# A change to a kernel

A Trainium2 kernel in Tile. Each change is traced through the code before it is run; then its result is given, and at the end why.

## The inputs

From the reference program:

~~~python
D_MODEL = 1024
BATCH = 1
SEQ = 1024
DEPTH = 1
HEAD_DIM = 64
MIX_WIDTH = D_MODEL
SB_WIDTH = MIX_WIDTH // 2
SB_HEADS = SB_WIDTH // HEAD_DIM
DF_V_DIM = 2 * HEAD_DIM
DF_WIDTH = MIX_WIDTH - SB_WIDTH
DF_HEADS = DF_WIDTH // DF_V_DIM
DF_QK_WIDTH = DF_HEADS * 2 * HEAD_DIM
IN_PROJ_WIDTH = 3 * SB_WIDTH + 2 * DF_QK_WIDTH + DF_WIDTH
SCALE = HEAD_DIM ** -0.5
Q_BLOCK = 128
ALIBI_SLOPES = tuple(2.0 ** (-8.0 * (h + 1) / DF_HEADS) for h in range(DF_HEADS))
N_GROUPS = 4
EXPERTS_PER_GROUP = 4
N_EXPERTS = N_GROUPS * EXPERTS_PER_GROUP
TOP_K_IN_GROUP = 2
D_EXPERT = D_MODEL // 2
PLE_DIM = 256
NORM_EPS = 1e-6
kernel_name = 'hymba_stickbreak_diffattn_hmoe_ple'
_drawn_inputs = setup_inputs
def setup_inputs(seed: int = 0) -> dict:
    key = jax.random.key(seed)
    ks = jax.random.split(key, 23)
    f32 = jnp.float32
    def nrm(k, shape, scale):
        return jax.random.normal(k, shape, f32) * scale
    def gain(k, shape):
        return 1.0 + 0.02 * jax.random.normal(k, shape, f32)
    return {
        'x': nrm(ks[0], (BATCH, SEQ, D_MODEL), 1.0),
        'p': nrm(ks[1], (DEPTH, BATCH, SEQ, PLE_DIM), 1.0),
        'g_mix': gain(ks[2], (DEPTH, D_MODEL)),
        'w_in': nrm(ks[3], (DEPTH, D_MODEL, IN_PROJ_WIDTH), D_MODEL ** -0.5),
        'lambda_q1': nrm(ks[4], (DEPTH, HEAD_DIM), 0.1),
        'lambda_k1': nrm(ks[5], (DEPTH, HEAD_DIM), 0.1),
        'lambda_q2': nrm(ks[6], (DEPTH, HEAD_DIM), 0.1),
        'lambda_k2': nrm(ks[7], (DEPTH, HEAD_DIM), 0.1),
        'g_sb_out': gain(ks[8], (DEPTH, SB_WIDTH)),
        'g_df_out': gain(ks[9], (DEPTH, DF_V_DIM)),
        'w_out': nrm(ks[10], (DEPTH, MIX_WIDTH, D_MODEL), MIX_WIDTH ** -0.5),
        'g_ffn': gain(ks[11], (DEPTH, D_MODEL)),
        'w_router_group': nrm(ks[12], (DEPTH, D_MODEL, N_GROUPS), D_MODEL ** -0.5),
        'b_router_group': nrm(ks[13], (DEPTH, N_GROUPS), 0.01),
        'w_router_expert': nrm(ks[14], (DEPTH, D_MODEL, N_EXPERTS), D_MODEL ** -0.5),
        'b_router_expert': nrm(ks[15], (DEPTH, N_EXPERTS), 0.01),
        'w_expert_gate': nrm(ks[16], (DEPTH, N_EXPERTS, D_MODEL, D_EXPERT), D_MODEL ** -0.5),
        'w_expert_up': nrm(ks[17], (DEPTH, N_EXPERTS, D_MODEL, D_EXPERT), D_MODEL ** -0.5),
        'w_expert_down': nrm(ks[18], (DEPTH, N_EXPERTS, D_EXPERT, D_MODEL), D_EXPERT ** -0.5),
        'g_ple': gain(ks[19], (DEPTH, D_MODEL)),
        'w_ple_gate': nrm(ks[20], (DEPTH, D_MODEL, D_MODEL), D_MODEL ** -0.5),
        'w_ple_proj': nrm(ks[21], (DEPTH, PLE_DIM, D_MODEL), PLE_DIM ** -0.5),
        'g_final': gain(ks[22], (D_MODEL,)),
    }
def setup_inputs(seed=0):
    import zlib
    import numpy as np
    out = dict(_drawn_inputs(seed))
    spreads = {}
    factors = {'lambda_q2': 3.162,
     'g_sb_out': 3.092,
     'g_df_out': 3.678,
     'g_ffn': 2.993,
     'b_router_group': 5.89,
     'b_router_expert': 8.0,
     'g_ple': 8.0,
     'g_final': 2.828}
    for name, (base, spread) in spreads.items():
        noise = np.random.default_rng([zlib.crc32(name.encode()), seed]).standard_normal(out[name].shape)
        drawn = base * np.exp(spread * noise) if base else spread * noise
        out[name] = __import__('jax').numpy.asarray(drawn.astype(out[name].dtype))
    for name, factor in factors.items():
        out[name] = (out[name] * factor).astype(out[name].dtype)
    return out
~~~

## The kernel

This version passes the check below. Parts that the changes do not touch are left out, as marked.

~~~python
import math
from contextlib import ExitStack
import concourse.bass as bass
import concourse.tile as tile
from concourse import mybir
FT = mybir.dt.float32
FR = mybir.dt.float32r
BF = mybir.dt.bfloat16
I32 = mybir.dt.int32
AF = mybir.ActivationFunctionType
OP = mybir.AluOpType
AX = mybir.AxisListType.X
PSUM = bass.MemoryType.PSUM
DRAM = bass.MemoryType.DRAM
D = 1024
S = 1024
NB = S // 128
NC = D // 128
EPS = 1e-6
NEG = -1e30
NE = 16
FE = 512
CAP = 192
TROWS = 1152 * NE
def bcast(ap, n):
    return bass.AP(tensor=ap.tensor, offset=ap.offset, ap=[[0, 128], [1, n]])
class Ctx:
    pass
def scatter(k, out, idx, src, before):
    i = k.nc.gpsimd.indirect_dma_start(out=out, out_offset=bass.IndirectOffsetOnAxis(ap=idx, axis=0),
                                       in_=src, in_offset=None)
    for o in before:
        k.tc.declare_no_dep(i.ins, o.ins, reason="other rows")
    before.append(i)
def split(nc, hi, lo, src):
    nc.scalar.activation(hi, src, AF.Copy)
    nc.vector.tensor_tensor(lo, src, hi.bitcast(FT), OP.subtract)
def rstd_of(nc, pool, ss, n, shape, tag):
    v = pool.tile(shape, FT, name="rs_v", tag=tag + "v")
    i = pool.tile(shape, I32, name="rs_i", tag=tag + "i")
    y = pool.tile(shape, FT, name="rs_y", tag=tag + "y")
    t = pool.tile(shape, FT, name="rs_t", tag=tag + "t")
# ... lines 43 to 54 left out
def rmsnorm_rows(nc, pool, out, x, g, junk, tag):
    ss = pool.tile([128, 1], FT, name="ss", tag=tag + "ss")
    nc.scalar.activation(junk, x, AF.Square, accum_out=ss)
    r = rstd_of(nc, pool, ss, D, [128, 1], tag)
    nc.vector.scalar_tensor_tensor(out, x, r, g, op0=OP.mult, op1=OP.mult)
def consts(k, ctx):
    nc, tc = k.nc, k.tc
    pool = ctx.enter_context(tc.tile_pool(name="consts", bufs=1))
    k.cp = pool
    ji = pool.tile([128, 128], I32, name="ji")
    nc.gpsimd.iota(ji, pattern=[[1, 128]], base=0, channel_multiplier=-1)
    k.ident = pool.tile([128, 128], FT, name="ident")
    nc.vector.tensor_scalar(k.ident, ji, 0.0, None, op0=OP.is_equal)
    k.identb = pool.tile([128, 128], BF, name="identb")
    nc.vector.tensor_copy(k.identb, k.ident)
    k.maskb = pool.tile([128, 128], BF, name="maskb")
    nc.vector.tensor_scalar(k.maskb, ji, 0.0, NEG, op0=OP.is_ge, op1=OP.mult)
    k.ones = pool.tile([128, 1], FT, name="ones")
    nc.vector.memset(k.ones, 1.0)
    lq = pool.tile([1, 4, 64], FT, name="lq")
    for i, a in enumerate((k.lambda_q1, k.lambda_k1, k.lambda_q2, k.lambda_k2)):
        nc.sync.dma_start(lq[:, i, :], a)
    lp = pool.tile([1, 2, 64], FT, name="lp")
    ls = pool.tile([1, 2], FT, name="ls")
# ... lines 79 to 82 left out
    lam = pool.tile([1, 1], FT, name="lam1")
    nc.vector.scalar_tensor_tensor(lam, ls[:, 1:2], -k.lam0, ls[:, 0:1], op0=OP.add, op1=OP.subtract)
    k.neglam = pool.tile([128, 1], FT, name="neglam")
    nc.gpsimd.partition_broadcast(k.neglam, lam, channels=128)
def norm_block(k, pa, pp, g, b):
    nc = k.nc
    xt = pa.tile([128, D], FT, name="xt", bufs=3)
# ... lines 90 to 92 left out
    ht = pa.tile([128, D], FT, name="ht", bufs=2)
    rmsnorm_rows(nc, pa, ht, xt, g, ht, "a")
    half, q0 = b // 4, (b % 4) * 128
    for c in range(0, NC, 4):
        ps = pp.tile([128, 4, 128], FT, name="tpa")
# ... lines 98 to 100 left out
def load_w(k, col, eng=None):
    nc = k.nc
    raw = k.wp.tile([128, NC, 128], FT, name="wraw", bufs=2)
    nc.sync.dma_start(raw, k.w_in[0, :, col:col + 128].rearrange("(c p) n -> p c n", p=128))
    hi = k.wp.tile([128, NC, 128], FR, name="whi", bufs=2)
    lo = k.wp.tile([128, NC, 128], FR, name="wlo", bufs=2)
    nc.scalar.activation(hi, raw, AF.Copy)
    (eng or nc.vector).tensor_tensor(lo, raw, hi.bitcast(FT), OP.subtract)
    return hi, lo
def group_items(k, W, spans, evac):
    nc = k.nc
    items = []
    for s0, s1 in spans:
# ... lines 114 to 116 left out
        def mm(c0, s0=s0, s1=s1, half=half, o=o, n=n, st=st):
            if c0 == 0:
                st["ps"] = k.pmm.tile([128, 512], FT, name="mm", bufs=2)
# ... lines 120 to 131 left out
HALVES = ((0, 512), (512, 1024))
QUARTERS = ((0, 256), (256, 512), (512, 768), (768, 1024))
ROWS2 = ((0, 64), (64, 128))
def evac_k(k, P):
    nc = k.nc
    def f(s0, s1, ps):
        s = slice(s0, s1)
        for i, (a, b) in enumerate(ROWS2):
            oa, ob = ROWS2[1 - i]
            nc.scalar.activation(P.K[i][a:b, s], ps[a:b], AF.Copy)
            nc.vector.tensor_tensor(P.K[i][oa:ob, s], ps[a:b], P.K[i][a:b, s].bitcast(FT), OP.subtract)
    return f
def evac_q(k, P, scale):
    nc = k.nc
    def f(s0, s1, ps):
        s = slice(s0, s1)
        for i, (a, b) in enumerate(ROWS2):
            oa, ob = ROWS2[1 - i]
            nc.scalar.activation(P.Qh[i][a:b, s], ps[a:b], AF.Copy, scale=scale)
            nc.vector.scalar_tensor_tensor(P.Ql[i][a:b, s], ps[a:b], scale, P.Qh[i][a:b, s].bitcast(FT),
                                           op0=OP.mult, op1=OP.subtract)
            nc.gpsimd.dma_start(P.Qh[i][oa:ob, s], P.Qh[i][a:b, s])
            nc.gpsimd.dma_start(P.Ql[i][oa:ob, s], P.Ql[i][a:b, s])
    return f
def evac_v(k, P):
    nc = k.nc
    def f(s0, s1, ps):
        n = (s1 - s0) // 128
        b0 = s0 // 128
        vt = k.wk.tile([128, 512], FT, name="vt", bufs=1)
        nc.scalar.activation(vt[:, :n * 128], ps, AF.Copy)
        pt = k.pmm.tile([128, 4, 128], FT, name="mm", bufs=2)
        def turn():
            for j in range(n):
                nc.tensor.transpose(pt[:, j, :], vt[:, j * 128:(j + 1) * 128], k.ident)
            with k.tc.high_priority(offset=k.boost):
                if P.df:
                    split(nc, P.V[:, 0, b0:b0 + n, :], P.V[:, 1, b0:b0 + n, :], pt[:, :n])
                else:
                    p4 = pt.rearrange("p j (h d) -> p j h d", h=2)
                    for h in range(2):
                        split(nc, P.V[:, h, b0:b0 + n, 0:64], P.V[:, h, b0:b0 + n, 64:128], p4[:, :n, h, :])
        P.turns.append(turn)
    return f
def pair(k, p):
    P = Ctx()
# ... lines 178 to 190 left out
def alloc_pair(k, P, pool):
    P.K = [pool.tile([128, S], FR, name=f"K{i}") for i in range(2)]
    P.Qh = [pool.tile([128, S], FR, name=f"Qh{i}") for i in range(2)]
    P.Ql = [pool.tile([128, S], FR, name=f"Ql{i}") for i in range(2)]
    P.V = pool.tile([128, 2, NB, 128], FR, name="V")
def weights_item(k, P, i, eng=None):
    def f():
        P.W[i] = load_w(k, P.cols[i], eng)
    return (0.0, f)
def value_projection(k, P):
    g = group_items(k, lambda: P.W[2], HALVES, evac_v(k, P))
    turn = (0.45, lambda: P.turns.pop(0)())
    return g[:4] + [turn], g[4:] + [turn]
def key_query_projection(k, P):
    items = group_items(k, lambda: P.W[0], HALVES, evac_k(k, P))
    items.append(weights_item(k, P, 2))
    return items + group_items(k, lambda: P.W[1], HALVES, evac_q(k, P, P.qscale))
def chunks_of(n):
    if n <= 512:
        return [(0, n)]
    w = (n // 128 + 1) // 2 * 128
    return [(0, n - w), (n - w, n)]
def scores(k, P, c, i, c0, c1, mask):
    nc = k.nc
    z = k.pz.tile([128, 512], FT, name="z", bufs=3)
    w = c1 - c0
    wm = max(w, 256)
    q = slice(i * 128, (i + 1) * 128)
    nc.tensor.matmul(z[:, :wm], P.Qh[c][:, q], P.K[c][:, c0:c0 + wm], start=True, stop=False)
    nc.tensor.matmul(z[:, :wm], P.Ql[c][:, q], P.K[c][:, c0:c0 + wm], start=False, stop=not mask)
    if mask:
        nc.tensor.matmul(z[:, w - 128:w], k.identb, k.maskb, start=False, stop=True)
    return z[:, :w]
def turn_rows(k, pr, rows, g, W):
    nc = k.nc
    ps = k.ptp.tile([128, 2, 2, 128], FT, name="tp", bufs=2)
    hi = k.wt.tile([128, 2, 2, 128], FR, name="wth")
    lo = k.wt.tile([128, 2, 2, 128], FR, name="wtl")
# ... lines 229 to 233 left out
    with k.tc.high_priority(offset=k.boost):
# ... lines 235 to 242 left out
def sb_row_items(k, P, h, i, out):
# ... lines 244 to 248 left out
    for c0, c1 in reversed(ch):
        def f(c0=c0, c1=c1):
            if c1 == n:
                st["b"] = k.rows.tile([128, S], FT, name="row")
                st["k"] = k.rows.tile([128, S], FT, name="keep", bufs=2)
            beta, keep = st["b"], st["k"]
            z = scores(k, P, h, i, c0, c1, c1 == n)
            nc.scalar.activation(keep[:, c0:c1], z, AF.Sigmoid, scale=-1.0)
            nc.scalar.activation(beta[:, c0:c1], z, AF.Sigmoid)
            if c0 == 0:
                a = keep[:, :n][:, ::-1]
                nc.vector.tensor_tensor_scan(a, a, k.zeros.to_broadcast([128, n]), 1.0, op0=OP.mult, op1=OP.add)
                nc.vector.tensor_tensor(beta[:, :n - 1], beta[:, :n - 1], keep[:, 1:n], OP.mult)
                out.append(beta)
        items.append(((c1 - c0) / 512 * 0.43, f))
    return items
def df_row_items(k, P, i, out):
# ... lines 266 to 271 left out
    for c in range(2):
        st = {}
        for x, (c0, c1) in enumerate(ch):
            def f(c=c, x=x, c0=c0, c1=c1, st=st):
                if x == 0:
                    st["row"] = (k.rows.tile([128, S], FT, name="keep", bufs=2) if c
                                 else k.rows.tile([128, S], FT, name="row"))
                    st["m"] = k.wk.tile([128, 4], FT, name="dfm", bufs=6)
                row, m = st["row"], st["m"]
                z = scores(k, P, c, i, c0, c1, False)
                nc.vector.tensor_tensor_reduce(row[:, c0:c1], z, k.dist[:, off + c0:off + c1], scale=1.0,
                                               scalar=-3e38, op0=OP.add, op1=OP.max, accum_out=m[:, x:x + 1])
                if x < len(ch) - 1:
                    return
                if len(ch) == 2:
                    nc.vector.tensor_tensor(m[:, 0:1], m[:, 0:1], m[:, 1:2], OP.max)
                nc.vector.tensor_scalar(m[:, 2:3], m[:, 0:1], -P.slope, None, op0=OP.mult)
                nc.scalar.activation(row[:, :n], row[:, :n], AF.Exp, scale=P.slope, bias=m[:, 2:3],
                                     accum_out=m[:, 3:4])
                r = k.wk.tile([128, 1], FT, name="dfr", bufs=6)
                nc.vector.reciprocal(r, m[:, 3:4])
                if c == 1:
                    nc.vector.tensor_tensor(r, r, k.neglam, OP.mult)
                es.append(row)
                rs.append(r)
                if c == 0:
                    nc.scalar.activation(row[:, :n], row[:, :n], AF.Copy, scale=r)
                else:
                    nc.vector.scalar_tensor_tensor(es[0][:, :n], row[:, :n], r, es[0][:, :n],
                                                   op0=OP.mult, op1=OP.add)
                    out.append(es[0])
            items.append(((c1 - c0) / 512 * 0.43, f))
    return items
def attend_items(k, P):
# ... lines 306 to 317 left out
    OT = {}
    def value_items(pr, h, rows):
        W = {}
        st = {}
        nj = 2 * pr + 2
        def turn(g):
            turn_rows(k, pr, rows, g, W)
        def value(g):
            if g == 0:
                st["po"] = k.ppv.tile([128, 256], FT, name="pv", bufs=1)
# ... lines 328 to 340 left out
            if h == 0:
                OT[pr] = k.wk.tile([128, 256], FT, name="ot", bufs=3)
            ot = OT[pr]
            with k.tc.high_priority(offset=k.boost):
                if P.df:
                    nc.scalar.activation(ot, po, AF.Copy)
                else:
                    (a, b), (oa, ob) = ROWS2[h], ROWS2[1 - h]
                    t = k.wk.tile([128, 256], FT, name="ofold", bufs=2)
# ... lines 350 to 352 left out
        T = [(0.43, lambda g=g: turn(g)) for g in range(pr + 1)]
        V = [(np * 0.107, lambda g=g: value(g)) for g in range(pr + 1)]
# ... lines 355 to 390 left out
def finish_o(k, ot, P, pr):
# ... lines 392 to 394 left out
    if P.df or P.ch:
        sq = k.wk.tile([128, 256], FT, name="sq", bufs=2)
# ... lines 397 to 405 left out
    ps = k.pz.tile([128, 512], FT, name="z", bufs=3)
    nc.tensor.matmul(ps[0:1, :256], k.ones, sq, start=True, stop=True)
    rw = k.wk.tile([1, 256], FT, name="rw", bufs=2)
    nc.scalar.activation(rw, ps[0:1, :256], AF.Copy)
    nc.sync.dma_start(k.ss_d[max(P.ch - 3, 0):max(P.ch - 3, 0) + 1, q], rw)
def distances(k):
    nc = k.nc
    k.dist = k.ac.tile([128, S], FT, name="sums")
    nc.gpsimd.iota(k.dist, pattern=[[1, S]], base=-(S - 128), channel_multiplier=-1,
                   allow_small_or_imprecise_dtypes=True)
    big = k.rows.tile([128, S], FT, name="row")
    nc.vector.tensor_scalar(big, k.dist, 0.0, NEG, op0=OP.is_gt, op1=OP.mult)
    nc.vector.tensor_tensor(k.dist, k.dist, big, OP.add)
def phase_attention(k):
# ... lines 420 to 423 left out
    hp = k.right.enter_context(tc.tile_pool(name="hT", bufs=1, side="right"))
    k.hT = [[hp.tile([128, NC, 512], FR, name=f"hT{h}{x}") for x in range(2)] for h in range(2)]
    k.wp = k.right.enter_context(tc.tile_pool(name="wp", bufs=2, side="right"))
    k.pmm = k.right.enter_context(tc.tile_pool(name="pmm", bufs=2, space=PSUM, side="right"))
    Ps = [pair(k, p) for p in range(8)]
    with tc.tile_pool(name="pa", bufs=2) as pa, tc.tile_pool(name="pap", bufs=4, space=PSUM) as pp:
        g = pa.tile([128, D], FT, name="gmix", bufs=1)
# ... lines 431 to 435 left out
    pool = lambda name, bufs, **kw: st.enter_context(
        tc.tile_pool(name=name, bufs=bufs, reuse_waits="tile", **kw))
# ... lines 438 to 443 left out
    qk.append(qk0.enter_context(tc.tile_pool(name="qk0", bufs=1, reuse_waits="tile")))
# ... lines 445 to 447 left out
    k.zeros = c1.tile([128, 1], FT, name="zeros")
    nc.gpsimd.memset(k.zeros, 0.0)
    k.sums = c1.tile([128, S], FT, name="sums")
    P = Ps[0]
# ... lines 452 to 459 left out
    for p in range(8):
        P = Ps[p]
# ... lines 462 to 486 left out
class OutPhase:
    def __init__(self, k):
# ... lines 489 to 491 left out
        pool = lambda name, bufs, **kw: self.st.enter_context(
            tc.tile_pool(name=name, bufs=bufs, reuse_waits="tile", side="right", **kw))
# ... lines 494 to 496 left out
        k.py = pool("py", 2, space=PSUM)
        self.gn = gn = wk.tile([128, NC], FT, name="gn", bufs=1)
# ... lines 499 to 502 left out
        self.gf = wk.tile([128, D], FT, name="gffn", bufs=1)
# ... lines 504 to 508 left out
    def bank(self, tag):
        k = self.k
        shape = [128, 512]
        if k.shared:
            return (k.pz.tile(shape, FT, name="z", bufs=3) if tag == "sm"
                    else k.ptp.tile(shape, FT, name="tp", bufs=2))
        return self.pb.tile(shape, FT, name="d" + tag, bufs=2)
    def own_banks(self):
        self.pb = self.st.enter_context(self.k.tc.tile_pool(name="db", bufs=2, space=PSUM, reuse_waits="tile"))
    def weights(self):
        k, nc = self.k, self.k.nc
        self.whi, self.wlo = [], []
        for c in range(NC):
            raw = self.wk.tile([128, D], FT, name="woraw", bufs=1)
            nc.sync.dma_start(raw, k.w_out[0, c * 128:(c + 1) * 128, :])
            self.whi.append(self.wo.tile([128, D], FR, name=f"woh{c}"))
            self.wlo.append(self.wo.tile([128, D], FR, name=f"wol{c}"))
            nc.scalar.activation(self.whi[c], raw, AF.Copy)
            nc.gpsimd.tensor_tensor(self.wlo[c], raw, self.whi[c].bitcast(FT), OP.subtract)
    def scales(self, qt):
        k, nc, wk = self.k, self.k.nc, self.wk
        ms = wk.tile([128, 2, 5], FT, name="ssn")
        with nc.allow_non_contiguous_dma(reason="rows to columns"):
            for bb in range(2):
                b = 2 * qt + bb
                nc.sync.dma_start(ms[:, bb, :], k.ss_d[:, b * 128:(b + 1) * 128].rearrange("c p -> p c"))
        nc.vector.tensor_scalar(ms[:, :, 0], ms[:, :, 0], 0.25, None, op0=OP.mult)
        self.rs[qt] = rstd_of(nc, wk, ms, 128, [128, 2, 5], "o")
    def normed(self, b):
# ... lines 538 to 541 left out
        raw = wk.tile([128, NC, 128], FT, name="oraw", bufs=2)
# ... lines 543 to 554 left out
        oh = wk.tile([128, NC, 128], FR, name="onh")
        ol = wk.tile([128, NC, 128], FR, name="onl")
        split(nc, oh, ol, raw)
        self.O[b] = oh, ol
    def proj_items(self, b):
        k, nc = self.k, self.k.nc
        st = {}
        def mm(hf, c0):
            oh, ol = self.O[b]
            f = slice(hf * 512, (hf + 1) * 512)
            if hf == 0 and c0 == 0:
                self.X1[b] = xt = self.wk.tile([128, D], FT, name="xt2", bufs=2)
                nc.sync.dma_start(xt, k.x[0, b * 128:(b + 1) * 128, :])
            if c0 == 0:
                st["ps"] = k.py.tile([128, 512], FT, name="y")
# ... lines 570 to 579 left out
    def items(self, b):
        pre = []
        if b == 0:
            pre.append((0.5, lambda: self.normed(0)))
        p = self.proj_items(b)
        if b + 1 < NB:
            p.insert(1, (0.5, lambda: self.normed(b + 1)))
        if b:
            p.insert(5, (2.7, lambda: self.tail(b - 1)))
        return pre + p
    def tail(self, b):
        k, nc, wk = self.k, self.k.nc, self.wk
        h2 = wk.tile([128, D], FT, name="h2", bufs=1)
        rmsnorm_rows(nc, wk, h2, self.X1[b], self.gf, h2, "d")
        nc.sync.dma_start(k.h2_d[b * 128:(b + 1) * 128, :], h2)
        hT = wk.tile([128, NC, 128], FT, name="h2T", bufs=1)
        for c in range(0, NC, 4):
            tp = self.bank("t")
            for j in range(4):
                nc.tensor.transpose(tp[:, j * 128:(j + 1) * 128], h2[:, (c + j) * 128:(c + j + 1) * 128], k.ident)
            nc.scalar.activation(hT[:, c:c + 4, :], tp.rearrange("p (c q) -> p c q", c=4), AF.Copy)
        lg = self.bank("sm")
        for c in range(NC):
            nc.tensor.matmul(lg[0:20, 0:128], k.wr[:, c, :], hT[:, c, :], start=(c == 0), stop=(c == NC - 1))
        lt = wk.tile([20, 128], FT, name="lt", bufs=1)
        nc.vector.tensor_copy(lt, lg[0:20, 0:128])
        lp = self.bank("sm")
        nc.tensor.transpose(lp[:, 0:20], lt, k.ident[0:20, 0:20])
        route(k, b, lp)
def route_consts(k):
    nc = k.nc
    p = k.cp
    k.wr = k.rt.tile([128, NC, 20], FT, name="wr", bufs=1)
    with nc.allow_non_contiguous_dma(reason="router weights"):
        nc.sync.dma_start(k.wr[:, :, 0:4], k.w_router_group[0].rearrange("(c p) n -> p c n", p=128))
        nc.sync.dma_start(k.wr[:, :, 4:20], k.w_router_expert[0].rearrange("(c p) n -> p c n", p=128))
    k.br = k.rt.tile([128, 20], FT, name="br", bufs=1)
    nc.sync.dma_start(k.br[:, 0:4], bcast(k.b_router_group, 4))
    nc.sync.dma_start(k.br[:, 4:20], bcast(k.b_router_expert, 16))
    io = k.rt.tile([128, 16], FT, name="io", bufs=1)
    nc.gpsimd.iota(io, pattern=[[1, 16]], base=0, channel_multiplier=0, allow_small_or_imprecise_dtypes=True)
    k.io = io
    k.wt16 = k.rt.tile([128, 16], FT, name="wt16", bufs=1)
    nc.vector.tensor_scalar(k.wt16, io, -1.0, 16.0, op0=OP.mult, op1=OP.add)
    k.acum = k.rt.tile([128, 16], BF, name="acum", bufs=1)
    nc.vector.memset(k.acum, 0.0)
    k.tri = k.rt.tile([128, 128], BF, name="tri", bufs=1)
    k.onesb = k.rt.tile([128, 128], BF, name="onesb", bufs=1)
    ji = k.rt.tile([128, 128], I32, name="ji2", bufs=1)
# ... lines 629 to 631 left out
    k.tok = k.rt.tile([128, 2, NB], I32, name="tok", bufs=1)
    nc.gpsimd.iota(k.tok, pattern=[[S, 2], [128, NB]], base=0, channel_multiplier=1)
def pick(k, sc, m, n, wts):
    nc, rt = k.nc, k.rt
    v = rt.tile([128, n], FT, name="pk_v", bufs=3)
    vm = rt.tile([128, 1], FT, name="pk_m", bufs=6)
    oh = rt.tile([128, n], FT, name="pk_o", bufs=6)
    nc.vector.scalar_tensor_tensor(v, sc, m, wts, op0=OP.is_equal, op1=OP.mult)
    nc.vector.reduce_max(vm, v, axis=AX)
    nc.vector.tensor_scalar(oh, v, vm, None, op0=OP.is_equal)
    return oh, vm
def route(k, b, lp):
    nc, rt = k.nc, k.rt
    col = lambda nm: rt.tile([128, 1], FT, name=nm, bufs=2)
    L = rt.tile([128, 20], FT, name="L")
    nc.vector.tensor_tensor(L, lp[:, 0:20], k.br, OP.add)
    G, E = L[:, 0:4], L[:, 4:20]
# ... lines 649 to 651 left out
    eg = rt.tile([128, 4], FT, name="eg")
# ... lines 653 to 656 left out
    pen = rt.tile([128, 4], FT, name="pen")
    nc.vector.tensor_scalar(pen, og, 1.0, 1e30, op0=OP.subtract, op1=OP.mult)
    Lm = rt.tile([128, 16], FT, name="Lm")
    nc.vector.tensor_tensor(Lm.rearrange("p (g e) -> p g e", g=4), E.rearrange("p (g e) -> p g e", g=4),
# ... lines 661 to 664 left out
    L2 = rt.tile([128, 16], FT, name="L2")
# ... lines 666 to 668 left out
    d, e21, den = col("dd"), col("e21"), col("den")
    nc.vector.tensor_tensor(d, m2, m1, OP.subtract)
    nc.scalar.activation(e21, d, AF.Exp)
    nc.vector.tensor_scalar(den, e21, 1.0, None, op0=OP.add)
# ... lines 673 to 675 left out
    A = rt.tile([128, 16], BF, name="A")
# ... lines 677 to 681 left out
    for i, (o, v) in enumerate(((o1, v1), (o2, v2))):
        j16 = rt.tile([128, 16], FT, name="j16")
        r = col("rk")
        nc.vector.scalar_tensor_tensor(j16, rk[:, 0:16], 16.0, o, op0=OP.mult, op1=OP.mult, accum_out=r)
        sl = rt.tile([128, 1], I32, name="slot", bufs=4)
        nc.vector.scalar_tensor_tensor(sl, r, 16.0, v, op0=OP.add, op1=OP.subtract)
        scatter(k, k.table, sl[:, 0:1], k.tok[:, i, b:b + 1], k.table_writes)
def route_tail(k):
    nc, rt, cp = k.nc, k.rt, k.cp
    k.put = cp.tile([128, NE], I32, name="put")
    nc.sync.dma_start(k.put, k.table[0:128 * NE, :].rearrange("(r e) o -> r (e o)", e=NE))
    k.puto = cp.tile([CAP - 128, NE], I32, name="puto")
    nc.sync.dma_start(k.puto, k.table[128 * NE:CAP * NE, :].rearrange("(r e) o -> r (e o)", e=NE))
    k.idxo = cp.tile([128, NE // 2], I32, name="idxo")
    k.idx = cp.tile([128, NE], I32, name="idx")
    ov = k.table[128 * NE:CAP * NE, :].rearrange("(r e t) o -> r e (t o)", e=NE // 2, t=2)
    with nc.allow_non_contiguous_dma(reason="token ids"):
        for t in range(2):
            nc.sync.dma_start(k.idxo[64 * t:64 * t + 64, :], ov[:, :, t])
    nc.vector.tensor_scalar(k.idx, k.put, S - 1, None, op0=OP.bitwise_and)
    nc.vector.tensor_scalar(k.idxo, k.idxo, S - 1, None, op0=OP.bitwise_and)
    cnt = k.bank("sm")
    nc.tensor.matmul(cnt[:, 0:16], k.onesb, k.acum, start=True, stop=True)
    n = rt.tile([128, 16], FT, name="cn_n", bufs=1)
    nc.vector.tensor_copy(n, cnt[:, 0:16])
    thr = rt.tile([128, 7], FT, name="cn_t", bufs=1)
    nc.gpsimd.iota(thr, pattern=[[128, 7]], base=CAP, channel_multiplier=0, allow_small_or_imprecise_dtypes=True)
    cmp = rt.tile([128, 16, 7], FT, name="cn_c", bufs=1)
    nc.vector.tensor_tensor(cmp, n[:, :, None].to_broadcast([128, 16, 7]),
                            thr[:, None, :].to_broadcast([128, 16, 7]), OP.is_gt)
    c = rt.tile([128, 16], FT, name="cn_x", bufs=1)
    nc.vector.reduce_sum(c, cmp, axis=AX)
    ce = rt.tile([128, 16], FT, name="cn_e", bufs=1)
    z = rt.tile([128, 1], FT, name="cn_z", bufs=1)
    nc.vector.memset(z, 0.0)
    nc.vector.tensor_tensor_scan(ce, c, z.to_broadcast([128, 16]), 0.0, op0=OP.add, op1=OP.add)
    M = rt.tile([128, 16, 16], FT, name="cn_m", bufs=1)
    nc.vector.tensor_tensor(M, ce[:, None, :].to_broadcast([128, 16, 16]),
                            k.io[:, :, None].to_broadcast([128, 16, 16]), OP.is_le)
    k.ek = cp.tile([128, 16], FT, name="ek")
    nc.vector.reduce_sum(k.ek, M, axis=AX)
    nc.vector.tensor_tensor(M, M, c[:, None, :].to_broadcast([128, 16, 16]), OP.mult)
    cs = rt.tile([128, 16], FT, name="cn_s", bufs=1)
    nc.vector.reduce_sum(cs, M, axis=AX)
    pid = rt.tile([128, 1], FT, name="cn_p", bufs=1)
    nc.gpsimd.iota(pid, pattern=[[1, 1]], base=CAP, channel_multiplier=1, allow_small_or_imprecise_dtypes=True)
    sk = rt.tile([128, 16], FT, name="cn_k", bufs=1)
    nc.vector.tensor_tensor(sk, k.io, cs, OP.subtract)
    nc.vector.tensor_scalar(sk, sk, 128.0, pid, op0=OP.mult, op1=OP.add)
    k.sk = cp.tile([128, 16], I32, name="sk")
    nc.vector.scalar_tensor_tensor(k.sk, sk, 16.0, k.ek, op0=OP.mult, op1=OP.add)
    k.nk = cp.tile([1, 1], I32, name="nk")
    nc.vector.tensor_copy(k.nk, ce[0:1, 15:16])
def phase_ple(k):
    nc = k.nc
    pl = k.ppp
    wh, wl = pl.tile([128, 2, D], FR, name="plh"), pl.tile([128, 2, D], FR, name="pll")
    for c in range(2):
        raw = pl.tile([128, D], FT, name="plraw", bufs=2)
        nc.sync.dma_start(raw, k.w_ple_proj[0, c * 128:(c + 1) * 128, :])
        split(nc, wh[:, c], wl[:, c], raw)
    for b in range(NB):
        pt = pl.tile([128, 256], FT, name="pin", bufs=2)
        nc.sync.dma_start(pt, k.p[0, 0, b * 128:(b + 1) * 128, :])
        tp = k.bank("t").rearrange("p (c q) -> p c q", c=4)
        for j in range(2):
            nc.tensor.transpose(tp[:, j, :], pt[:, j * 128:(j + 1) * 128], k.ident)
        ph, pw = (pl.tile([128, 2, 128], FR, name=n, bufs=2) for n in ("pTh", "pTl"))
        split(nc, ph, pw, tp[:, 0:2])
        o = pl.tile([128, D], FT, name="ppo", bufs=2)
        for hf in range(2):
            f = slice(hf * 512, (hf + 1) * 512)
            ps = k.py.tile([128, 512], FT, name="y")
            for c in range(2):
                nc.tensor.matmul(ps, ph[:, c], wh[:, c, f], start=(c == 0), stop=False)
                nc.tensor.matmul(ps, ph[:, c], wl[:, c, f], start=False, stop=False)
                nc.tensor.matmul(ps, pw[:, c], wh[:, c, f], start=False, stop=(c == 1))
            nc.scalar.activation(o[:, f], ps, AF.Copy)
        nc.sync.dma_start(k.pp_d[b * 128:(b + 1) * 128, :], o)
class Moe:
    def __init__(self, k):
        self.k, self.st = k, ExitStack()
        self.wp = self.pool("mw", 2, side="right")
        self.xp = self.pool("mx", 2, side="right")
        self.pt = self.pool("mtp", 2, space=PSUM, side="right")
        self.XT, self.W, self.Wd = {}, {}, {}
    def pool(self, name, bufs, **kw):
        return self.st.enter_context(self.k.tc.tile_pool(name=name, bufs=bufs, reuse_waits="tile", **kw))
    def banks(self):
        self.pgu = self.pool("mgu", 2, space=PSUM)
        self.py = self.pool("mpy", 1, space=PSUM)
    def fetch(self, idx):
        k = self.k
        xr = self.xp.tile([128, D], FT, name="xr", bufs=3)
        k.nc.gpsimd.indirect_dma_start(out=xr, out_offset=None, in_=k.h2_d,
                                       in_offset=bass.IndirectOffsetOnAxis(ap=idx, axis=0))
        return xr
    def tokens(self, xr, places):
        k, nc = self.k, self.k.nc
        for c in range(0, NC, 4):
            tp = self.pt.tile([128, 4, 128], FT, name="mt")
            for j in range(4):
                nc.tensor.transpose(tp[:, j, :], xr[:, (c + j) * 128:(c + j + 1) * 128], k.ident)
            for e, lo, n, p0 in places:
                hi, bl = self.XT[e]
                s = (slice(None), slice(c, c + 4), slice(lo, lo + n))
                src = tp[:, :, p0:p0 + n]
                with k.tc.high_priority(offset=150):
                    nc.scalar.activation(hi[s], src, AF.Copy)
                    nc.vector.tensor_tensor(bl[s], src, hi[s].bitcast(FT), OP.subtract)
    def new_x(self, e):
        self.XT[e] = (self.xp.tile([128, NC, CAP], FR, name="xh", bufs=2),
                      self.xp.tile([128, NC, CAP], BF, name="xbl", bufs=2))
    def prepare(self, e):
        k = self.k
        if e % 2 == 0:
            self.new_x(e)
            self.new_x(e + 1)
            self.tokens(self.fetch(k.idxo[:, e // 2:e // 2 + 1]), [(e, 128, 64, 0), (e + 1, 128, 64, 64)])
        self.tokens(self.fetch(k.idx[:, e:e + 1]), [(e, 0, 128, 0)])
    def weights(self, i):
        k, nc, wp = self.k, self.k.nc, self.wp
        e, f = divmod(i, 4)
        W = []
        for w, nm in ((k.w_expert_gate, "g"), (k.w_expert_up, "u")):
            raw = wp.tile([128, NC, 128], FT, name="mraw" + nm)
            nc.sync.dma_start(raw, w[0, e, :, f * 128:(f + 1) * 128].rearrange("(c p) n -> p c n", p=128))
            hi = wp.tile([128, NC, 128], FR, name="mhi" + nm)
            bl = wp.tile([128, NC, 128], BF, name="mbl" + nm)
            nc.scalar.activation(hi, raw, AF.Copy)
            nc.vector.tensor_tensor(bl, raw, hi.bitcast(FT), OP.subtract)
            W.append((hi, bl))
        self.W[i] = W
    def weights_down(self, i):
        k, nc, wp = self.k, self.k.nc, self.wp
        e, f = divmod(i, 4)
        raw = wp.tile([128, D], FT, name="mrawd")
        nc.sync.dma_start(raw, k.w_expert_down[0, e, f * 128:(f + 1) * 128, :])
        wh, wl = wp.tile([128, D], FR, name="mdh"), wp.tile([128, D], BF, name="mdl")
        nc.scalar.activation(wh, raw, AF.Copy)
        nc.vector.tensor_tensor(wl, raw, wh.bitcast(FT), OP.subtract)
        self.Wd[i] = wh, wl
    def gate_up(self, i, between, wait):
        nc, xp = self.k.nc, self.xp
        xh, xl = self.XT[i // 4]
        xv = top(xh)
        ps = self.pgu.tile([128, 2, CAP], FT, name="gu")
        for x, (hi, bl) in enumerate(self.W.pop(i)):
            hv = top(hi)
            for c in range(NC):
                if between and x * NC + c >= wait:
                    between.pop(0)()
                nc.tensor.matmul(ps[:, x], hi[:, c], xh[:, c], start=(c == 0), stop=False)
                nc.tensor.matmul(ps[:, x], hv[:, c], xl[:, c], start=False, stop=False)
                nc.tensor.matmul(ps[:, x], bl[:, c], xv[:, c], start=False, stop=(c == NC - 1))
        with self.k.tc.high_priority(offset=150):
            sg = xp.tile([128, CAP], FT, name="sg")
            nc.scalar.activation(sg, ps[:, 0], AF.Silu)
            nc.vector.tensor_tensor(sg, sg, ps[:, 1], OP.mult)
            hh, hl = xp.tile([128, CAP], FR, name="hidh", bufs=3), xp.tile([128, CAP], BF, name="hidl", bufs=3)
            nc.scalar.activation(hh, sg, AF.Copy)
            nc.vector.tensor_tensor(hl, sg, hh.bitcast(FT), OP.subtract)
        return hh, hl
    def down(self, i, hid, ya, yb):
        mm = self.k.nc.tensor.matmul
        f = i % 4
        wh, wl = self.Wd.pop(i)
        hh, hl = hid
        hv, wv = top(hh), top(wh)
        first, last = f == 0, f == 3
        out = []
        for hf in range(2):
            s = slice(hf * 512, (hf + 1) * 512)
            a, b = ya[hf], yb[hf]
            out += [
                lambda s=s, a=a: mm(a, hh[:, 0:128], wh[:, s], start=first, stop=False),
                lambda s=s, a=a: mm(a, hv[:, 0:128], wl[:, s], start=False, stop=False),
                lambda s=s, a=a: mm(a, hl[:, 0:128], wv[:, s], start=False, stop=last),
                lambda s=s, b=b: mm(b[0:64], hh[:, 128:CAP], wh[:, s], start=first, stop=False),
                lambda s=s, b=b: (mm(b[0:64], hv[:, 128:CAP], wl[:, s], start=False, stop=last),
                                  mm(b[64:128], hl[:, 128:CAP], wv[:, s], start=first, stop=last)),
            ]
        return out
    def finish(self, e, ya, yb):
        k, nc, xp = self.k, self.k.nc, self.xp
        oa = xp.tile([128, D], FT, name="yo")
        ob = xp.tile([128, D], FT, name="yo")
        with k.tc.high_priority(offset=150):
            for hf in range(2):
                s = slice(hf * 512, (hf + 1) * 512)
                if hf:
                    nc.vector.tensor_copy(oa[:, s], ya[hf])
                else:
                    nc.scalar.activation(oa[:, s], ya[hf], AF.Copy)
                nc.scalar.activation(ob[0:64, s], yb[hf][64:128], AF.Copy)
                nc.vector.tensor_tensor(ob[0:64, s], ob[0:64, s], yb[hf][0:64], OP.add)
        scatter(k, k.y_d, k.put[:, e:e + 1], oa, k.y_writes)
        scatter(k, k.y_d, k.puto[:, e:e + 1], ob[0:64], k.y_writes)
    def start(self):
        self.weights(0)
        self.weights(1)
        self.weights_down(0)
        self.weights_down(1)
        self.prepare(0)
    def run(self):
        n = 4 * NE
        hid = {0: self.gate_up(0, [], 0)}
        y = {}
        for i in range(1, n + 2):
            if i + 1 < n:
                self.weights(i + 1)
                self.weights_down(i + 1)
            if i % 4 == 1 and i // 4 + 1 < NE:
                self.prepare(i // 4 + 1)
            do, f = [], 0
            if i >= 2:
                j = i - 2
                e, f = divmod(j, 4)
                if f == 0:
                    if e >= NE - NC:
                        final_weights(self.k, e - (NE - NC))
                    y[e] = [[self.py.tile([128, 512], FT, name=f"y{nm}{h}") for h in range(2)] for nm in "ab"]
                do = self.down(j, hid.pop(j), *y[e])
            if i < n:
                hid[i] = self.gate_up(i, do, (6, 3, 3, 0)[f])
            for g in do:
                g()
            if i >= 2 and f == 3:
                self.finish(e, *y.pop(e))
        self.st.close()
def top(t):
    v = t.bitcast(BF)
    if len(t.shape) == 2:
        return v.rearrange("p (n two) -> p n two", two=2)[:, :, 1]
    return v.rearrange("p c (n two) -> p c n two", two=2)[:, :, :, 1]
def phase_rest(k):
    nc, tc = k.nc, k.tc
    with tc.tile_pool(name="rs", bufs=1) as sp, tc.tile_pool(name="rp", bufs=1, space=PSUM) as pp:
        it = sp.tile([128, 12], FT, name="it")
# ... lines 921 to 923 left out
        wd = k.w_expert_down[0].rearrange("e f d -> (e f) d")
        off = lambda ap: bass.IndirectOffsetOnAxis(ap=ap, axis=0)
        with tc.For_i(0, n, 1) as i:
            ek = sp.tile([128, 1], FT, name="r_e")
            nc.vector.tensor_copy(ek, k.ek[:, bass.ds(i, 1)])
            sl = sp.tile([128, 1], I32, name="r_s")
            nc.vector.tensor_copy(sl, k.sk[:, bass.ds(i, 1)])
            b1 = sp.tile([128, 2], FT, name="r_b")
            nc.vector.tensor_scalar(b1[:, 0:1], ek, float(D), None, op0=OP.mult)
            nc.vector.tensor_scalar(b1[:, 1:2], ek, float(FE), None, op0=OP.mult)
            wi = sp.tile([128, 12], I32, name="r_w")
            nc.vector.tensor_scalar(wi[:, 0:8], it[:, 0:8], b1[:, 0:1], None, op0=OP.add)
            nc.vector.tensor_scalar(wi[:, 8:12], it[:, 0:4], b1[:, 1:2], None, op0=OP.add)
            ti = sp.tile([128, 1], I32, name="r_t")
            nc.gpsimd.indirect_dma_start(out=ti, out_offset=None, in_=k.table, in_offset=off(sl[:, 0:1]))
            tg = sp.tile([128, 1], I32, name="r_g")
            nc.vector.tensor_scalar(tg, ti, S - 1, None, op0=OP.bitwise_and)
            xr = sp.tile([128, D], FT, name="r_x")
            nc.gpsimd.indirect_dma_start(out=xr, out_offset=None, in_=k.h2_d, in_offset=off(tg[:, 0:1]))
            xT = sp.tile([128, NC, 128], FT, name="r_xT")
            for c in range(0, NC, 4):
                tp = pp.tile([128, 4, 128], FT, name="r_tp")
                for j in range(4):
                    nc.tensor.transpose(tp[:, j, :], xr[:, (c + j) * 128:(c + j + 1) * 128], k.ident)
                nc.vector.tensor_copy(xT[:, c:c + 4], tp)
            ps = [pp.tile([128, FE], FT, name=f"r_p{x}") for x in range(2)]
            for c in range(NC):
                for x, w in enumerate((wg, wu)):
                    t = sp.tile([128, FE], FT, name="r_wt", bufs=3)
                    nc.gpsimd.indirect_dma_start(out=t, out_offset=None, in_=w, in_offset=off(wi[:, c:c + 1]))
                    nc.tensor.matmul(ps[x], xT[:, c], t, start=(c == 0), stop=(c == NC - 1))
            hid = sp.tile([128, FE], FT, name="r_h")
            nc.scalar.activation(hid, ps[0], AF.Silu)
            nc.vector.tensor_tensor(hid, hid, ps[1], OP.mult)
            hT = sp.tile([128, 4, 128], FT, name="r_hT")
            tp = pp.tile([128, 4, 128], FT, name="r_tp")
            for j in range(4):
                nc.tensor.transpose(tp[:, j, :], hid[:, j * 128:(j + 1) * 128], k.ident)
            nc.vector.tensor_copy(hT, tp)
            yo = sp.tile([128, D], FT, name="r_o")
            y = [pp.tile([128, 512], FT, name=f"r_y{h}") for h in range(2)]
            for f in range(4):
                t = sp.tile([128, D], FT, name="r_wd", bufs=2)
# ... lines 967 to 972 left out
def final_weights(k, c):
    nc = k.nc
    if c == 0:
        k.fw = k.left.enter_context(k.tc.tile_pool(name="fw", bufs=1, reuse_waits="tile"))
        k.fwh, k.fwl = [], []
    raw = k.fw.tile([128, D], FT, name="fraw", bufs=1)
    nc.sync.dma_start(raw, k.w_ple_gate[0, c * 128:(c + 1) * 128, :])
    k.fwh.append(k.fw.tile([128, D], FR, name=f"fwh{c}"))
    k.fwl.append(k.fw.tile([128, D], FR, name=f"fwl{c}"))
    split(nc, k.fwh[c], k.fwl[c], raw)
def phase_final(k):
    nc, tc = k.nc, k.tc
    with tc.tile_pool(name="fk", bufs=2, reuse_waits="tile") as wk, \
            tc.tile_pool(name="fp", bufs=4, space=PSUM, reuse_waits="tile") as pp:
        gp = wk.tile([128, D], FT, name="gple", bufs=1)
        nc.sync.dma_start(gp, bcast(k.g_ple, D))
        gl = wk.tile([128, D], FT, name="gfin", bufs=1)
        nc.sync.dma_start(gl, bcast(k.g_final, D))
        X2, H = {}, {}
        def front(b):
            rows = slice(b * 128, (b + 1) * 128)
            x2 = wk.tile([128, D], FT, name="x2", bufs=4)
            nc.sync.dma_start(x2, k.x1_d[rows, :])
            for i in range(2):
                yg = wk.tile([128, D], FT, name="yg", bufs=4)
                nc.sync.dma_start(yg, k.y_d[i * S + b * 128:i * S + (b + 1) * 128, :])
                nc.vector.scalar_tensor_tensor(x2, yg, k.wts[:, i, b:b + 1], x2, op0=OP.mult, op1=OP.add)
            h3 = wk.tile([128, D], FT, name="h3")
            rmsnorm_rows(nc, wk, h3, x2, gp, h3, "f")
            hh, hl = (wk.tile([128, NC, 128], FR, name=n, bufs=3) for n in ("h3h", "h3l"))
            for c in range(0, NC, 4):
                tp = pp.tile([128, 4, 128], FT, name="ft")
                for j in range(4):
                    nc.tensor.transpose(tp[:, j, :], h3[:, (c + j) * 128:(c + j + 1) * 128], k.ident)
                split(nc, hh[:, c:c + 4], hl[:, c:c + 4], tp)
            X2[b], H[b] = x2, (hh, hl)
        def gate(b):
            hh, hl = H[b]
            pt = wk.tile([128, D], FT, name="ppi")
            nc.sync.dma_start(pt, k.pp_d[b * 128:(b + 1) * 128, :])
            gt = wk.tile([128, D], FT, name="gt")
            for hf in range(2):
                f = slice(hf * 512, (hf + 1) * 512)
                ps = pp.tile([128, 512], FT, name="fy")
                for c in range(NC):
# ... lines 1018 to 1020 left out
                nc.scalar.activation(gt[:, f], ps, AF.Sigmoid)
                nc.vector.tensor_tensor(gt[:, f], gt[:, f], pt[:, f], OP.mult)
                nc.vector.tensor_tensor(gt[:, f], X2[b][:, f], gt[:, f], OP.add)
            o = wk.tile([128, D], FT, name="fo")
# ... lines 1025 to 1032 left out
def hybrid_kernel(tc, ins, out, dbg={}):
# ... lines 1034 to 1040 left out
    with ExitStack() as ctx:
        k.dp = ctx.enter_context(tc.tile_pool(name="dram", bufs=1, space=DRAM))
        dram = lambda n, s, t=FT: dbg[n] if n in dbg else k.dp.tile(s, t, name=n + "_d")
# ... lines 1044 to 1050 left out
        zt = k.cp.tile([128, TROWS // 128], I32, name="zt")
# ... lines 1052 to 1056 left out
        k.wts = k.cp.tile([128, 2, NB], FT, name="wts")
        out = phase_attention(k)
        with tc.tile_pool(name="ple", bufs=1, reuse_waits="tile") as k.ppp:
# ... lines 1060 to 1070 left out
_INS = ['x', 'p', 'g_mix', 'w_in', 'lambda_q1', 'lambda_k1', 'lambda_q2', 'lambda_k2', 'g_sb_out', 'g_df_out',
        'w_out', 'g_ffn', 'w_router_group', 'b_router_group', 'w_router_expert', 'b_router_expert',
        'w_expert_gate', 'w_expert_up', 'w_expert_down', 'g_ple', 'w_ple_gate', 'w_ple_proj', 'g_final']
_OUTS = [((1, 1024, 1024), 'float32')]
def kernel(**inputs):
# ... lines 1076 to 1082 left out
    for name in _INS:
        a = _np.ascontiguousarray(inputs[name])
        arrays[f"in_{name}_dram"] = a
        args[name] = nc.dram_tensor(f"in_{name}_dram", a.shape, _mybir.dt.from_np(a.dtype),
                                    kind="ExternalInput").ap()
    outs = []
    for i, (shape, dtype) in enumerate(_OUTS):
        dt = _mybir.dt.from_np(_np.dtype(dtype))
        outs.append(nc.dram_tensor(f"out_{i}_dram", shape, dt, kind="ExternalOutput").ap())
    with _tile.TileContext(nc) as tc:
        hybrid_kernel(tc, args, outs[0])
    r = _run(nc, [arrays], core_ids=[0])
    return r.results[0]["out_0_dram"]
~~~

## The check

Each version is built for the chip and then run in the instruction-level simulator with its race detector on. The run must end, and the outputs must be finite and agree with the reference within bounds. A version can fail by a data race, a semaphore race, a deadlock, NaN or inf, wrong values, a read of memory that it has not written, or a refusal by the build. The simulator fills memory that was never written with NaN and refuses most reads of bytes that still belong to an earlier tile. Tile gives a tile its slot at its first write; tiles of one tag take their slots in the order in which the code first writes them, while other ready work may be reordered; a deadlock over slots is found when the kernel is built. The race detector takes semaphore waits and drains, with what follows from them, as order. Queue order serves between TensorE's matmuls and transposes, except in the row-tile case below; on another engine it does not order a compute instruction's write after an earlier compute instruction's read, whatever the distance. It also counts as data races, when nothing orders them, two engines on one PSUM bank and 32-partition quadrant, reads included; two matmuls from different row tiles of one tiling mode into one bank and quadrant; and two Pool instructions in which different Q7 cores both read or both write the same 16 partitions, the cores being counted from each operand's start partition. A wait on an engine's compute instruction covers its earlier compute instructions. Most reads of SBUF or PSUM bytes last written under another tensor's name are refused, padding included.

## Change 1, to the kernel above

~~~diff
--- before.py
+++ after.py
@@ -776,29 +776,33 @@
         k.nc.gpsimd.indirect_dma_start(out=xr, out_offset=None, in_=k.h2_d,
                                        in_offset=bass.IndirectOffsetOnAxis(ap=idx, axis=0))
         return xr
-    def tokens(self, xr, places):
+    def turn(self, xr, places, c):
         k, nc = self.k, self.k.nc
-        for c in range(0, NC, 4):
-            tp = self.pt.tile([128, 4, 128], FT, name="mt")
-            for j in range(4):
-                nc.tensor.transpose(tp[:, j, :], xr[:, (c + j) * 128:(c + j + 1) * 128], k.ident)
-            for e, lo, n, p0 in places:
-                hi, bl = self.XT[e]
-                s = (slice(None), slice(c, c + 4), slice(lo, lo + n))
-                src = tp[:, :, p0:p0 + n]
-                with k.tc.high_priority(offset=150):
-                    nc.scalar.activation(hi[s], src, AF.Copy)
-                    nc.vector.tensor_tensor(bl[s], src, hi[s].bitcast(FT), OP.subtract)
+        tp = self.pt.tile([128, 4, 128], FT, name="mt")
+        for j in range(4):
+            nc.tensor.transpose(tp[:, j, :], xr[:, (c + j) * 128:(c + j + 1) * 128], k.ident)
+        for e, lo, n, p0 in places:
+            hi, bl = self.XT[e]
+            s = (slice(None), slice(c, c + 4), slice(lo, lo + n))
+            src = tp[:, :, p0:p0 + n]
+            with k.tc.high_priority(offset=150):
+                nc.scalar.activation(hi[s], src, AF.Copy)
+                nc.vector.tensor_tensor(bl[s], src, hi[s].bitcast(FT), OP.subtract)
     def new_x(self, e):
         self.XT[e] = (self.xp.tile([128, NC, CAP], FR, name="xh", bufs=2),
                       self.xp.tile([128, NC, CAP], BF, name="xbl", bufs=2))
     def prepare(self, e):
         k = self.k
+        todo = []
+        main = self.fetch(k.idx[:, e:e + 1])
         if e % 2 == 0:
             self.new_x(e)
             self.new_x(e + 1)
-            self.tokens(self.fetch(k.idxo[:, e // 2:e // 2 + 1]), [(e, 128, 64, 0), (e + 1, 128, 64, 64)])
-        self.tokens(self.fetch(k.idx[:, e:e + 1]), [(e, 0, 128, 0)])
+            rest = self.fetch(k.idxo[:, e // 2:e // 2 + 1])
+            places = [(e, 128, 64, 0), (e + 1, 128, 64, 64)]
+            todo += [lambda c=c: self.turn(rest, places, c) for c in (0, 4)]
+        todo += [lambda c=c: self.turn(main, [(e, 0, 128, 0)], c) for c in (0, 4)]
+        return todo
     def weights(self, i):
         k, nc, wp = self.k, self.k.nc, self.wp
         e, f = divmod(i, 4)
@@ -821,7 +825,7 @@
         nc.scalar.activation(wh, raw, AF.Copy)
         nc.vector.tensor_tensor(wl, raw, wh.bitcast(FT), OP.subtract)
         self.Wd[i] = wh, wl
-    def gate_up(self, i, between, wait):
+    def gate_up(self, i, between):
         nc, xp = self.k.nc, self.xp
         xh, xl = self.XT[i // 4]
         xv = top(xh)
@@ -829,8 +833,8 @@
         for x, (hi, bl) in enumerate(self.W.pop(i)):
             hv = top(hi)
             for c in range(NC):
-                if between and x * NC + c >= wait:
-                    between.pop(0)()
+                if x * NC + c in between:
+                    between.pop(x * NC + c)()
                 nc.tensor.matmul(ps[:, x], hi[:, c], xh[:, c], start=(c == 0), stop=False)
                 nc.tensor.matmul(ps[:, x], hv[:, c], xl[:, c], start=False, stop=False)
                 nc.tensor.matmul(ps[:, x], bl[:, c], xv[:, c], start=False, stop=(c == NC - 1))
@@ -882,17 +886,19 @@
         self.weights(1)
         self.weights_down(0)
         self.weights_down(1)
-        self.prepare(0)
+        for f in self.prepare(0):
+            f()
     def run(self):
         n = 4 * NE
-        hid = {0: self.gate_up(0, [], 0)}
+        todo = []
+        hid = {0: self.gate_up(0, {})}
         y = {}
         for i in range(1, n + 2):
             if i + 1 < n:
                 self.weights(i + 1)
                 self.weights_down(i + 1)
             if i % 4 == 1 and i // 4 + 1 < NE:
-                self.prepare(i // 4 + 1)
+                todo = self.prepare(i // 4 + 1)
             do, f = [], 0
             if i >= 2:
                 j = i - 2
@@ -902,10 +908,15 @@
                         final_weights(self.k, e - (NE - NC))
                     y[e] = [[self.py.tile([128, 512], FT, name=f"y{nm}{h}") for h in range(2)] for nm in "ab"]
                 do = self.down(j, hid.pop(j), *y[e])
+            w = (6, 4, 4, 0)[f]
+            at = {w + x: g for x, g in enumerate(do)}
+            for x in ((1, 14) if i % 4 in (2, 3) else ()):
+                if todo:
+                    at[x if f else x + 1] = todo.pop(0)
             if i < n:
-                hid[i] = self.gate_up(i, do, (6, 3, 3, 0)[f])
-            for g in do:
-                g()
+                hid[i] = self.gate_up(i, at)
+            for x in sorted(at):
+                at[x]()
             if i >= 2 and f == 3:
                 self.finish(e, *y.pop(e))
         self.st.close()
~~~

### Trace

1. Hunks in order.
 - `tokens` becomes `turn(xr, places, c)`: one half (c = 0 or 4), one `mt` PSUM tile, four transposes, evacuation into `XT[e]`.
 - `prepare`: `main` is fetched before `rest` (tag `xr`, bufs 3). Turns are returned as a list of lambdas: 4 for even e, 2 for odd.
 - `gate_up(i, between)`: `between` is a dict keyed by slot x*NC+c, 0..15.
 - `start` runs all turns at once. `run` stores `todo`.
 - `run` builds `at` from `do` at offset w, adds turns by `at[x if f else x + 1]`, passes it on, then runs what remains in sorted order.

2. Names and lambdas. In `prepare`, `rest` and `places` are bound once per call and `c=c` is a default, so each lambda sees its own values. For odd e only `main` is used. `new_x(e)` and `new_x(e + 1)` still precede every turn that looks up `self.XT[e]`. Operands are the same as before: a PSUM source, with FR and BF outputs in SBUF, on ScalarE and VectorE. Nothing new in legality.

3. Do the turns finish before their reader? prepare(1) at i=1 gives 2 turns. At i=1, `i % 4 in (2, 3)` is false. At i=2 both are placed. gate_up(4) reads XT[1] at i=4. For prepare(2) at i=5, the 4 turns are placed as rest0 and rest4 at i=6, main0 and main4 at i=7. gate_up(8) follows. Last: prepare(15) at i=57, turns at i=58, gate_up(60) at i=60. At i=61 `i // 4 + 1` is 16, so no prepare. The list is always empty when it is replaced. No XT is read unfilled.

4. Could the slots deadlock? XT[3] takes XT[1]'s slot, free only after gate_up(7). rest0 and rest4 at i=6 take both `mt` slots and their evacuations into XT[3] wait for gate_up(7). main0, issued inside gate_up(7) at key 1, needs a third `mt`, so it waits for that too. No matmul of gate_up(7) depends on main0, and other ready work may pass it. The `mt` and `xh` first-write orders are consistent: rest0, rest4, main0, main4; XT[2], then XT[3]. `gu` and `sg` are other tags. `xr`: main(2) and rest(2) occupy two of three slots and main(3) at i=9 is next, so no cycle is closed there. The old code had the same chain issued earlier, and this one is looser.

5. Dict keys, by hand. `down` builds per hf: three lambdas on `a`, one on `b[0:64]`, one tuple lambda. That is 5, times two halves, 10. So x in `enumerate(do)` is 0..9.
 - f=1 and 2: w=4, keys 4..13.
 - f=3: w=0, keys 0..9.
 - f=0: w=6, keys 6..15.
 i%4==3 means j%4 = 1, f=1, turns go to 1 and 14: both free. i%4==2 means f=0, turns go to `x + 1`, that is 2 and 15. Key 2 is free. Key 15 is do[9].

6. Is key 15 really assigned twice? At i=2: `at = {6: do[0], ..., 15: do[9]}`. The loop over (1, 14): x=1 sets at[2]=todo[0]; `todo` still holds one, so x=14 sets at[15]=todo[1]. A dict assignment replaces the value, so do[9] is gone. Neither `gate_up` nor `for x in sorted(at)` can call it. The same happens at i=6 (4 turns, two popped), i=10, and on to i=58. At i=62 `todo` is empty and do[9] survives. So experts 0 to 14 each lose one item.

7. What is do[9] for f=0? It is hf=1's tuple:
 `mm(b[0:64], hv[:, 128:CAP], wl[:, s], start=False, stop=last)` and
 `mm(b[64:128], hl[:, 128:CAP], wv[:, s], start=first, stop=last)`, with first true.
 The first is one low-order term into yb[1][0:64]. The second is the only start=True matmul for partitions 64..127 of yb[1]. do[8], `mm(b[0:64], ..., start=first)`, survives, but it writes quadrants 0 and 1.

8. Does do[8]'s start clear quadrants 2 and 3? The Trainium skill's PSUM page says that the zero region is the bank times the 32-partition quadrants the matmul writes. An output on partitions 0..63 covers quadrants 0 and 1 only. So the bits of quadrants 2 and 3 stay as the bank's former user left them.

9. Next touch of yb[1][64:128]: at i=3 (j=1, f=1) do[9] runs with `start=first` = False. Where a bit is set, it adds onto the data in the bank. For expert 0 the bank is one that earlier phases used; which tile was last there rests partly on left-out lines. For expert 1 it is plain: `py` has bufs=1, so tag yb1 has one slot, and expert 0's three later matmuls (f=1, 2, 3) wrote all 512 columns of partitions 64..127. Every bit there is set, or already was. VectorE and ScalarE reads in `finish` do not change bits. So expert 1's f=1 matmul accumulates onto expert 0's tile, at the latest; for expert 0 the same holds over whatever columns earlier matmuls marked.

10. How does it show? An accumulating matmul takes its old operand from bytes that this tile never wrote: they belong to an earlier tile. Under the check's rule such a read is refused. Could it be NaN? The banks have been through earlier phases, so never-written bytes are unlikely. Could values decide it? If the accumulation is not counted as a read, `ob[0:64, s]` gets stale sums via `yb[hf][64:128]`. In expert 0 these could be of order one or more from a foreign tile; in later experts they are the running sum of small `hl` terms, and the lost low-order products are small as well. Wrong values would then rest mostly on expert 0.

11. Remaining places. A race: transposes and matmuls are all TensorE on full or matching row tiles, and Tile orders the evacuations. `bl[s]` follows `hi[s]` as before. The leftover loop at i=64 and 65 runs all ten keys in order. `y[e]` slot waits: the first write remains do[0], and yb[1]'s first write is do[8]. Nothing else is dropped.

12. Weighing. The lost start at i=2 is certain on every schedule, as it is plain Python. The first consequence met is the matmul with start False into yb[1][64:128] with set bits left by an earlier tile. The forecast is a refused read of another tile's data; the next likely outcome is wrong values in columns 512..1023 for tokens ranked past 128.

Verdict before the run: it reads memory that it has not written, or goes out of bounds (chance of passing: 4 in 100).

### Result

The version read memory that it had not written, or went out of bounds.

~~~text
RuntimeError: Attempt to read data for psum tensor yb1_8625 (id: 578) accessed memory that's potentially conflicting with
  - pv_6398 (line 327, 
~~~

## Trying a fix

Steps 5 and 6 found this fault, and steps 9 and 10 its effect: `yb1_8625` is a `yb1` tile whose matmul without its start read bytes of `pv_6398` (line 327). The message is cut after that tile. A repair can keep `do` and the turns on separate keys.

~~~diff
--- before.py
+++ after.py
@@ -909,5 +909,5 @@
                     y[e] = [[self.py.tile([128, 512], FT, name=f"y{nm}{h}") for h in range(2)] for nm in "ab"]
                 do = self.down(j, hid.pop(j), *y[e])
-            w = (6, 4, 4, 0)[f]
+            w = (5, 4, 4, 0)[f]
             at = {w + x: g for x, g in enumerate(do)}
             for x in ((1, 14) if i % 4 in (2, 3) else ()):
~~~

With f=0 the ten items of `do` take keys 5 to 14 and the turns keys 2 and 15, so both matmuls of `do[9]` run again. Keys for f=1, 2 and 3 stay free of overlap. The down matmuls start one slot earlier, but Tile still makes their first writes wait for `finish` of the expert before. The remaining risk is a second fault, hidden so far, in what runs after the refused read; step 4 found no closed cycle over the `mt` and `xh` slots, and change 1 was built. Chance of passing: 90 in 100.

The patched version passed the check.

The patch cures the fault: each of the ten items and both turns runs once at f = 0, and the pass confirms that `yb1` is started again; the patched version was not run on a chip. It gives up one slot of wait before the down matmuls at f = 0, keeps the turns where the change put them, and adds no ordering wait. `at` still overwrites silently if its constants change; the printed keys for f = 1, 2 and 3 show no second place to mend.

## Why change 1 failed

The Trainium skill's PSUM page gives the rule: a start clears the written-bits only of the bank's 32-partition quadrants that its matmul writes, and a matmul without one adds where the bit is set. The old list kept that start: `between.pop(0)()` and `for g in do:` ran every item once. A chip would add stale sums silently (not run), besides losing the f = 0 `hv`·`wl` and `hl`·`wv` terms.

The trace in hindsight. The forecast was right. Steps 5 and 6 decided it, and recounted they hold; steps 7 to 9 give the right consequence.

Step 10 is false in "in later experts they are the running sum of small `hl` terms": with no start until expert 15, whatever expert 0 added onto from the foreign tile stays in the sum through expert 14. So "mostly on expert 0" is false as well.

The result answers part of step 9's doubt about the former user, which rested partly on left-out lines: the refusal names `pv`, but other former users are not excluded. Step 4's scheduling argument was not closed by a line; the patched version, which places the turns at the same trips and the same keys, builds and ends.

To carry over. When queued matmuls are moved into a dict keyed by slot, write out the key range for every phase and compare it with every other key added. An overwritten key loses its item, which is wrong whatever the item does; if it carried the only start=True for its PSUM quadrants, later matmuls there also add onto old data wherever the written-bits are set.
